# Forward pass of a two-block model mixing convolution, recurrence, mLSTM, pooling, attention

A Trainium2 kernel in Tile, and a series of changes to it. Each change is traced through the code, then its result is given.

Activations are kept as 128-partition feature chunks by 1024 tokens and worked on in halves of 512 columns. The operands of `mm3` are split, by `split` or by like code in `weight` and `norm1`, into a high and a low float32r part, and `mm3` adds three products per term into one PSUM tile on TensorE. ScalarE applies activation functions and copies, VectorE does elementwise work, GpSimd does masks and some sums, and DMAs from the Sync queue load weights and pass branch results through DRAM tiles. Tiles come from pools with a fixed number of slots per tag (`N_TMP`, `N_PS`, `N_W`, `N_ROLL`, and one slot per page tag). Tile derives all semaphores from the reads and writes of each tile, and a slot passes on once every accessor of its former tile has finished.

## The inputs

The reference program's inputs, by name, type and shape:

~~~text
x: float32 [1, 1024, 1024]
g_mix: float32 [1, 1024]
w_in: float32 [1, 1024, 7168]
b_in: float32 [1, 7168]
conv_a_w: float32 [1, 31, 1024]
conv_a_b: float32 [1, 1024]
ln_g: float32 [1, 1024]
ln_b: float32 [1, 1024]
w_a_out: float32 [1, 1024, 1024]
conv_b_w: float32 [1, 4, 1536]
conv_b_b: float32 [1, 1536]
w_rg_a: float32 [1, 16, 96, 96]
b_rg_a: float32 [1, 1536]
w_rg_x: float32 [1, 16, 96, 96]
b_rg_x: float32 [1, 1536]
lam: float32 [1, 1536]
w_b_out: float32 [1, 1536, 1024]
w_o: float32 [1, 1024, 1024]
g_mlp: float32 [1, 1024]
w_1: float32 [1, 1024, 4096]
w_2: float32 [1, 4096, 1024]
g_final: float32 [1024]
mem_2: float32 [1, 256, 1024]
norm_g_2: float32 [1, 1024]
w_in_2: float32 [1, 1024, 4616]
b_gates_2: float32 [1, 8]
conv_w_2: float32 [1, 4, 1024]
conv_b_2: float32 [1, 1024]
mlstm_norm_g_2: float32 [1, 512]
pool_w_2: float32 [1, 4, 128, 128]
pool_scale_2: float32 [1, 512]
mem_norm_g_2: float32 [1, 1024]
w_mem_kv_2: float32 [1, 1024, 1024]
w_out_2: float32 [1, 1536, 1024]
final_norm_g_2: float32 [1024]
~~~

## The kernel

This version passes the check below. Parts that the changes do not touch are left out, as marked.

~~~python
from contextlib import ExitStack
import numpy as np
import concourse.bass as bass
import concourse.tile as tile
from concourse import mybir
F32 = mybir.dt.float32
F32R = mybir.dt.float32r
AF = mybir.ActivationFunctionType
ALU = mybir.AluOpType
AX = mybir.AxisListType
P = 128
S = 1024
HALF = 512
D = 1024
EPS = 1e-6
KC = D // P
N_RNN = 16
HEAD = 96
N_MEM = 256
SCALE = 128.0 ** -0.5
V_COLS = (
    ("g_mix", 8), ("b_in", 56), ("conv_a_b", 8), ("ln_g", 8), ("ln_b", 8),
# ... lines 23 to 27 left out
V_OFF = {}
# ... lines 29 to 32 left out
V_TOTAL = _o
RNN_ORDER = np.concatenate([np.concatenate([np.arange(HEAD) + (4 * g + j) * HEAD, np.arange(32) + (4 * g + 3) * HEAD + 32 * j])
                            for g in range(4) for j in range(3)])
IN_ORDER = np.concatenate([np.arange(2048), 2048 + RNN_ORDER, 3584 + RNN_ORDER, np.arange(5120, 7168)])
class Act:
    def __init__(self, n):
        self.n = n
        self.h = {}
        self.l = {}
    def H(self, hf, k):
        return self.h[hf, k // 2][:, k % 2, :]
    def L(self, hf, k):
        return self.l[hf, k // 2][:, k % 2, :]
class Builder:
    def __init__(self, nc, tc, io, out):
        self.nc, self.tc, self.io, self.out = nc, tc, io, out
        self.n = 0
    def name(self, s):
        self.n += 1
        return f"{s}_{self.n}"
    def page(self, tag, dt=F32, shape=(P, S)):
        return self.pages.tile(list(shape), dt, tag=tag, name=self.name(tag))
    def roll(self, dt=F32, shape=(P, S)):
        return self.rolls.tile(list(shape), dt, tag="roll", name=self.name("roll"))
    def tmp(self, tag, dt=F32, shape=(P, HALF)):
        return self.tmps[tag].tile(list(shape), dt, tag=tag, name=self.name(tag))
    def load(self, src, tag="ld"):
        t = self.tmp(tag)
        self.nc.sync.dma_start(t, src)
        return t
    def small(self, shape=(P, 1), tag="small"):
        return self.smalls.tile(list(shape), F32, tag=tag, name=self.name(tag))
    def psum(self, shape=(P, HALF), tag="pm"):
        return self.psums[tag].tile(list(shape), F32, tag=tag, name=self.name(tag))
    def vec(self, name, i=0, n=1):
        o = V_OFF[name] + i
        return self.pv[:, o:o + n]
    def urgent(self):
        return self.tc.high_priority(offset=URGENT)
    def weight(self, src, cols=1024):
        nc = self.nc
        with self.tc.high_priority(offset=W_AHEAD):
            st = self.wst.tile([P, cols], F32, tag="wst", name=self.name("wst"))
            nc.sync.dma_start(st, src)
            h = self.wh.tile([P, cols], F32R, tag="wh", name=self.name("wh"))
            nc.scalar.activation(h, st, AF.Copy)
            l = self.wl.tile([P, cols], F32R, tag="wl", name=self.name("wl"))
            nc.vector.tensor_tensor(l, st, h.bitcast(F32), ALU.subtract)
        return h, l
    def mm3(self, ps, terms, ordered=False):
        n = len(terms) * 3
        i = 0
        if ordered:
            for aH, aL, bH, bL in terms:
                for a, b in ((aL, bH), (aH, bL), (aH, bH)):
                    self.nc.tensor.matmul(ps, a, b, start=i == 0, stop=i == n - 1)
                    i += 1
            return
        for aH, aL, bH, bL in terms:
            for a, b in ((aL, bH), (aH, bL)):
                self.nc.tensor.matmul(ps, a, b, start=i == 0, stop=i == n - 1)
                i += 1
        for aH, aL, bH, bL in terms:
            self.nc.tensor.matmul(ps, aH, bH, start=i == 0, stop=i == n - 1)
            i += 1
    def split(self, srcap, H, L):
        self.nc.scalar.activation(H, srcap, AF.Copy)
        self.nc.vector.tensor_tensor(L, srcap, H.bitcast(F32), ALU.subtract)
    def ct(self, w, act, hf, ordered=False):
        h, l = w
        ps = self.psum()
        self.mm3(ps, [(h[:, k * P:(k + 1) * P], l[:, k * P:(k + 1) * P], act.H(hf, k), act.L(hf, k))
                      for k in range(KC)], ordered)
        return ps
    def act_pages(self, act, hf, pr, tag):
        act.h[hf, pr] = self.page(f"{tag}h{hf}{pr}", F32R, (P, 2, HALF))
        act.l[hf, pr] = self.page(f"{tag}l{hf}{pr}", F32R, (P, 2, HALF))
    def ext_pages(self, act, hf, pr, e):
        act.h[hf, pr] = self.page(f"e{e}", F32R, (P, 2, HALF))
        act.l[hf, pr] = self.page(f"e{e + 2}", F32R, (P, 2, HALF))
    def square_sum(self, acc, x, scale=1.0, eng=None):
        nc = self.nc
        sq = self.tmp("row" if acc is None else "c", shape=(P, x.shape[-1]))
        nc.scalar.activation(sq, x, AF.Square, scale=scale)
        if acc is None:
            return sq
        (eng or nc.vector).tensor_tensor(acc, acc, sq, ALU.add)
        return acc
    def spread(self, acc, const):
        n = acc.shape[-1]
        h, l = self.tmp("c", F32R, (P, n)), self.tmp("c", F32R, (P, n))
        self.split(acc, h, l)
        ps = self.psum((P, n), "pa")
        self.nc.tensor.matmul(ps, const, l, start=True, stop=False)
        self.nc.tensor.matmul(ps, const, h, start=False, stop=True)
        return ps
    def rsqrt(self, v, eps, tag="c", out=None):
        nc, V = self.nc, self.nc.vector
        n = v.shape[-1]
        y, t = self.tmp(tag, shape=(P, n)), self.tmp(tag, shape=(P, n))
        if eps:
            nc.scalar.activation(y, v, AF.Ln, bias=self.epsc if eps == EPS else self.eps2c)
        else:
            nc.scalar.activation(y, v, AF.Ln)
        nc.scalar.activation(y, y, AF.Exp, scale=-0.5)
        if eps:
            V.scalar_tensor_tensor(t, v, eps, y, ALU.add, ALU.mult)
        else:
            V.tensor_tensor(t, v, y, ALU.mult)
        V.scalar_tensor_tensor(t, t, -0.5, y, ALU.mult, ALU.mult)
        out = y if out is None else out
        V.scalar_tensor_tensor(out, t, 1.5, y, ALU.add, ALU.mult)
        return out
    def scaled(self, act, hf, xs, g, rs, tag="act"):
        for k in range(KC):
            if k % 2 == 0:
                self.act_pages(act, hf, k // 2, tag)
            t = self.tmp("c")
            self.nc.vector.scalar_tensor_tensor(t, xs[k], g[:, k:k + 1], rs, ALU.mult, ALU.mult)
            self.split(t, act.H(hf, k), act.L(hf, k))
    def setup(self):
        nc = self.nc
        c = self.consts
        self.pv = c.tile([P, V_TOTAL], F32, name="pv")
        nc.sync.dma_start(self.pv, self.io["pv"])
        self.ident = c.tile([P, P], F32, name="ident")
# ... lines 159 to 161 left out
        self.epsc = c.tile([P, 1], F32, name="epsc")
        nc.gpsimd.memset(self.epsc, EPS)
        self.eps2c = c.tile([P, 1], F32, name="eps2c")
# ... lines 165 to 167 left out
        for n, f in (("mean_d", 1.0 / D), ("mean_h", 1.0 / P), ("ones_r", 1.0)):
            t = c.tile([P, P], F32R, name=n)
            nc.scalar.activation(t, ones, AF.Copy, scale=f)
            setattr(self, n, t)
        self.gg = c.tile([P, KC], F32, name="gg")
        nc.vector.tensor_tensor(self.gg, self.vec("g_final", 0, KC), self.vec("norm_g_2", 0, KC), ALU.mult)
    def softplus_lam(self):
# ... lines 175 to 177 left out
        def t(n):
            return c.tile([P, N_RNN], F32, name=n)
# ... lines 180 to 199 left out
    def norm1(self):
# ... lines 201 to 207 left out
        for hf in range(2):
            sl = slice(hf * HALF, (hf + 1) * HALF)
            acc = None
            for k in range(KC):
                xk = x[k][:, sl]
                nc.sync.dma_start(xk, self.io["x"][k][:, sl])
                if k % 2 == 0:
                    th, tl = (f"e{k // 2}", f"e{4 + k // 2}") if hf == 0 else (f"acth1{k // 2}", f"actl1{k // 2}")
                    self.raw.h[hf, k // 2] = self.page(th, F32R, (P, 2, HALF))
                    self.raw.l[hf, k // 2] = self.page(tl, F32R, (P, 2, HALF))
                H, L = self.raw.H(hf, k), self.raw.L(hf, k)
                nc.scalar.activation(H, xk, AF.Copy, scale=g[:, k:k + 1])
                V.scalar_tensor_tensor(L, xk, g[:, k:k + 1], H.bitcast(F32), ALU.mult, ALU.subtract)
                acc = self.square_sum(acc, xk)
            t = self.tmp("row")
            self.rsqrt(self.spread(acc, self.mean_d), EPS, out=t)
            rs.append(t)
            self.branch_a_raw(hf, rs[hf])
            if hf == 0:
                self.scaled(self.h, 0, [t[:, sl] for t in x], g, rs[0])
        self.scaled(self.h, 1, [t[:, sl] for t in x], g, rs[1])
    def branch_a_raw(self, hf, rs):
        nc, V = self.nc, self.nc.vector
        sl = slice(hf * HALF, (hf + 1) * HALF)
        for c in range(2):
            if hf == 0:
                wv = self.weight(self.io["w_in"][c])
                wg = self.weight(self.io["w_in"][8 + c])
                self.a_first[c] = (wv, wg, self.roll())
            wv, wg, u = self.a_first[c]
            psg = self.ct(wg, self.raw, hf, c == 0 and hf == 0)
            sg = self.tmp("b")
            V.tensor_tensor(sg, psg, rs, ALU.mult)
            nc.scalar.activation(sg, sg, AF.Sigmoid, bias=self.vec("b_in", 8 + c))
            psv = self.ct(wv, self.raw, hf, c == 0 and hf == 0)
            t = self.tmp("b")
            V.tensor_tensor(t, psv, rs, ALU.mult)
            V.scalar_tensor_tensor(u[:, sl], t, self.vec("b_in", c), sg, ALU.add, ALU.mult)
    def branch_a_pair(self, c0):
        nc = self.nc
        us = [self.page(f"e{4 + c}") if c < 4 else self.roll() for c in (c0, c0 + 1)]
        ws = [(self.weight(self.io["w_in"][c]), self.weight(self.io["w_in"][8 + c])) for c in (c0, c0 + 1)]
        for hf in range(2):
            sl = slice(hf * HALF, (hf + 1) * HALF)
            for c, u, (wv, wg) in zip((c0, c0 + 1), us, ws):
                psg = self.ct(wg, self.h, hf)
                sg = self.tmp("b")
                nc.scalar.activation(sg, psg, AF.Sigmoid, bias=self.vec("b_in", 8 + c))
                psv = self.ct(wv, self.h, hf)
                nc.vector.scalar_tensor_tensor(u[:, sl], psv, self.vec("b_in", c), sg, ALU.add, ALU.mult)
        for c, u in zip((c0, c0 + 1), us):
            self.uc[c] = self.page(f"e{c}")
            self.conv_a(c, u, self.uc[c])
    def conv_a(self, c, u, uc):
        V = self.nc.vector
        def w(s):
            return self.vec("conv_a_w", c * 31 + 30 - s)
        step = CONV_STEP
        for s in range(31):
            with self.tc.high_priority(offset=-step * s):
                if s == 0:
                    self.nc.scalar.activation(uc, u, AF.Identity, scale=w(0), bias=self.vec("conv_a_b", c))
                else:
                    V.scalar_tensor_tensor(uc[:, s:], u[:, :S - s], w(s), uc[:, s:], ALU.mult, ALU.add)
    def branch_b_in(self, c, j, v_d):
        nc, V = self.nc, self.nc.vector
        w = self.weight(self.io["w_in"][16 + c])
        xb = self.page("x6")
        for hf in range(2):
            ps = self.ct(w, self.h, hf)
            nc.scalar.activation(xb[:, hf * HALF:(hf + 1) * HALF], ps, AF.Identity, bias=self.vec("b_in", 16 + c))
        v = self.page("x7")
        def wt(s):
            return self.vec("conv_b_w", c * 4 + 3 - s)
        nc.scalar.activation(v, xb, AF.Identity, scale=wt(0), bias=self.vec("conv_b_b", c))
        for s in range(1, 4):
            V.scalar_tensor_tensor(v[:, s:], xb[:, :S - s], wt(s), v[:, s:], ALU.mult, ALU.add)
        for hf in range(2):
            nc.sync.dma_start(v_d[hf][32 * j:32 * j + 32, :], v[HEAD:P, hf * HALF:(hf + 1) * HALF])
        vh = self.page(f"x{j}", F32R)
        vl = self.page(f"x{3 + j}", F32R)
        self.split(v, vh, vl)
        return vh, vl
# ... lines 291 to 389 left out
    def ln_apply(self, hf):
        sl = slice(hf * HALF, (hf + 1) * HALF)
        for c in range(8):
            if c % 2 == 0:
                self.act_pages(self.u, hf, c // 2, "act")
            self.split(self.uc[c][:, sl], self.u.H(hf, c), self.u.L(hf, c))
    def mixer_in(self):
# ... lines 397 to 416 left out
        self.ln_apply(1)
    def load_split(self, act, hf, srcs, first, tag, ld="ld"):
        for i, src in enumerate(srcs):
            k = first + i
# ... lines 421 to 427 left out
    def mixer_out(self):
# ... lines 429 to 447 left out
        for pr in range(4):
# ... lines 449 to 451 left out
            for hf in range(2):
                for j, w in ((0, w0), (1, w1)):
                    c = 2 * pr + j
                    sg = self.load(self.sig_dram[8 + c][hf])
                    ps = self.psum()
                    terms = [(w[0][:, k * P:(k + 1) * P], w[1][:, k * P:(k + 1) * P], p.H(hf, k), p.L(hf, k))
                             for k in range(8)]
# ... lines 459 to 466 left out
        for hf in range(2):
            for c in range(8):
                if c % 2 == 0:
                    self.act_pages(mx, hf, c // 2, "act")
                self.split(m1[c][:, hf * HALF:(hf + 1) * HALF], mx.H(hf, c), mx.L(hf, c))
        return mx
    def load_p(self, p, hf):
        self.load_split(p, hf, [self.p_dram[c][hf] for c in range(12)], 0, "act", "a")
    def out_proj(self, mx):
        nc, V = self.nc, self.nc.vector
        self.x1 = [None] * 8
        h2 = Act(KC)
        acc = [None, None]
        for b in range(2):
            ws = [self.weight(self.io["w_o"][4 * b + i]) for i in range(4)]
            for hf in range(2):
                sl = slice(hf * HALF, (hf + 1) * HALF)
                for i in range(4):
                    c = 4 * b + i
                    if hf == 0:
                        self.x1[c] = self.page(f"x{c}")
                    xr = self.load(self.io["x"][c][:, sl])
                    ps = self.ct(ws[i], mx, hf)
                    V.tensor_tensor(self.x1[c][:, sl], ps, xr, ALU.add)
                    acc[hf] = self.square_sum(acc[hf], self.x1[c][:, sl])
                if b == 1:
                    rs = self.rsqrt(self.spread(acc[hf], self.mean_d), EPS)
                    self.scaled(h2, hf, [t[:, sl] for t in self.x1], self.vec("g_mlp", 0, KC), rs)
        return h2
    def ct4(self, w, j, act, hf, first=0):
        ps = self.psum()
        h, l = w
        self.mm3(ps, [(h[:, j * HALF + k * P:j * HALF + (k + 1) * P], l[:, j * HALF + k * P:j * HALF + (k + 1) * P],
                       act.H(hf, first + k), act.L(hf, first + k)) for k in range(4)])
        return ps
    def mlp(self, h2):
        nc, V, A = self.nc, self.nc.vector, self.nc.scalar
        h3 = Act(KC)
        for e in range(8):
            if e == 6:
                self.mem = self.mem_norm()
            f = Act(4)
            ws = [self.weight(self.io["w_1"][4 * e + i]) for i in range(4)]
            for hf in range(2):
                for pr in range(2):
                    self.ext_pages(f, hf, pr, hf * 4 + pr)
                for i in range(4):
                    ps = self.ct(ws[i], h2, hf, e == 0 and i == 0)
                    t = self.tmp("b")
                    with self.urgent():
                        A.activation(t, ps, AF.Relu)
                    t2 = self.tmp("b")
                    V.tensor_tensor(t2, t, t, ALU.mult)
                    self.split(t2, f.H(hf, i), f.L(hf, i))
            w2 = [self.weight(self.io["w_2"][4 * e + i]) for i in range(4)]
            for hf in range(2):
                sl = slice(hf * HALF, (hf + 1) * HALF)
                acc1 = acc2 = None
                for c in range(8):
                    ps = self.ct4(w2[c // 2], c % 2, f, hf)
                    x = self.x1[c][:, sl]
                    with self.urgent():
                        V.tensor_tensor(x, ps, x, ALU.add)
                    if e == 7:
                        acc1 = self.square_sum(acc1, x)
                        acc2 = self.square_sum(acc2, x, self.vec("g_final", c), nc.gpsimd)
                if e == 7:
                    V.scalar_tensor_tensor(acc2, acc1, EPS, acc2, ALU.mult, ALU.add)
                    rs = self.rsqrt(self.spread(acc2, self.mean_d), EPS * EPS)
                    self.scaled(h3, hf, [t[:, sl] for t in self.x1], self.gg, rs)
                    rs1 = self.rsqrt(self.spread(acc1, self.mean_d), EPS, out=acc1)
                    with self.tc.high_priority(offset=-LATE):
                        for c in range(8):
                            x = self.x1[c][:, sl]
                            V.scalar_tensor_tensor(x, x, self.vec("g_final", c), rs1, ALU.mult, ALU.mult)
                            nc.sync.dma_start(self.x_dram[c][hf], x)
        return h3
    def gates(self, h3):
        nc, V, A, G = self.nc, self.nc.vector, self.nc.scalar, self.nc.gpsimd
        w = self.weight(self.io["w_in_2"][32])
        gb = V_OFF["gate_b"]
        self.acol = self.consts.tile([P, 8, 4], F32, name="acol")
        last = None
        for hf in range(2):
            sl = slice(hf * HALF, (hf + 1) * HALF)
            ig, lf, y, u, z = [self.tmp("a", shape=(4, HALF)) for _ in range(5)]
            ps = self.ct(w, h3, hf)
            V.tensor_scalar(ig, ps[0:4, :], self.pv[0:4, gb:gb + 1], None, ALU.add)
            V.tensor_scalar(lf, ps[32:36, :], self.pv[32:36, gb:gb + 1], None, ALU.add)
            A.activation(y, lf, AF.Abs)
            A.activation(y, y, AF.Exp, scale=-1.0)
            V.tensor_scalar(u, y, 1.0, None, ALU.add)
            A.activation(z, u, AF.Ln)
            V.scalar_tensor_tensor(y, u, -1.0, y, ALU.add, ALU.subtract)
            A.activation(u, z, AF.Exp, scale=-1.0)
            V.tensor_tensor(u, u, y, ALU.mult)
            V.tensor_tensor(z, z, u, ALU.subtract)
            V.scalar_tensor_tensor(lf, lf, 0.0, z, ALU.min, ALU.subtract)
            V.tensor_tensor_scan(u, lf, lf, last[:, 0:1] if hf else 0.0, ALU.add, ALU.bypass)
            V.tensor_tensor(ig, ig, u, ALU.subtract)
            V.tensor_tensor_scan(y, ig, ig, last[:, 1:2] if hf else 0.0, ALU.max, ALU.max)
            if hf == 0:
                last = self.consts.tile([4, 2], F32, name="scan_last")
                V.tensor_copy(last[:, 0:1], u[:, HALF - 1:HALF])
                V.tensor_copy(last[:, 1:2], y[:, HALF - 1:HALF])
            nc.sync.dma_start(self.rows_dram[0][hf], y)
            V.tensor_tensor(u, u, y, ALU.add)
            A.activation(u, u, AF.Exp, scale=-1.0)
            nc.sync.dma_start(self.rows_dram[1][hf], u)
            pt = self.psum((P, 4, 4), "pa")
            for j in range(4):
                nc.tensor.transpose(pt[:, j, :], ig[:, j * P:(j + 1) * P], self.ident[:4, :4])
            V.tensor_copy(self.acol[:, hf * 4:hf * 4 + 4, :], pt)
    def qk_proj(self, h, h3, tags):
        nc, V, A = self.nc, self.nc.vector, self.nc.scalar
        qk = []
        for i, c in enumerate((h, 4 + h)):
            w = self.weight(self.io["w_in_2"][c])
            raw = self.roll()
            for hf in range(2):
                ps = self.ct(w, h3, hf)
                A.activation(raw[:, hf * HALF:(hf + 1) * HALF], ps, AF.Copy)
            cv = self.roll()
            def wt(s):
                return self.vec("conv_w_2", c * 4 + 3 - s)
            V.tensor_scalar(cv, raw, wt(0), self.vec("conv_b_2", c), ALU.mult, ALU.add)
            for s in range(1, 4):
                V.scalar_tensor_tensor(cv[:, s:], raw[:, :S - s], wt(s), cv[:, s:], ALU.mult, ALU.add)
            A.activation(cv, cv, AF.Silu)
            H = self.page(tags[2 * i], F32R)
            L = self.page(tags[2 * i + 1], F32R)
            self.split(cv, H, L)
            qk += [H, L]
        return qk
    def v_proj(self, hp, h3, tags):
        nc, V, A = self.nc, self.nc.vector, self.nc.scalar
        ws = [self.weight(self.io["w_v_2"][2 * hp + g]) for g in range(2)]
        vh = [self.page(t, F32R, (P, 4, 256)) for t in tags[:2]]
        vl = [self.page(t, F32R, (P, 4, 256)) for t in tags[2:]]
        for t2 in range(4):
            hf = t2 // 2
            ps = self.psum((P, 2, 256))
            for j in range(2):
                sl = slice((t2 % 2 * 2 + j) * P, (t2 % 2 * 2 + j + 1) * P)
                self.mm3(ps[:, j, :], [(h3.H(hf, k)[:, sl], h3.L(hf, k)[:, sl],
                                        ws[k // 4][0][:, (k % 4) * 256:(k % 4 + 1) * 256],
                                        ws[k // 4][1][:, (k % 4) * 256:(k % 4 + 1) * 256]) for k in range(KC)])
            o = slice(t2 % 2 * 2, t2 % 2 * 2 + 2)
            self.split(ps, vh[hf][:, o, :], vl[hf][:, o, :])
        def get(h, j):
            o = slice((h % 2) * P, (h % 2 + 1) * P)
            return vh[j // 4][:, j % 4, o], vl[j // 4][:, j % 4, o]
        return get
    def oz_proj(self, h, h3):
        A, V = self.nc.scalar, self.nc.vector
        wo = self.weight(self.io["w_in_2"][8 + h])
        wz = self.weight(self.io["w_in_2"][12 + h])
        r = []
        for hf in range(2):
            so = self.tmp("b")
            A.activation(so, self.ct(wo, h3, hf), AF.Sigmoid)
            sz = self.tmp("b")
            A.activation(sz, self.ct(wz, h3, hf), AF.Silu)
            r.append((so, sz))
        return r
    def mlstm_attn(self, h, qk, v, oz):
        nc, V, A, G = self.nc, self.nc.vector, self.nc.scalar, self.nc.gpsimd
        qH, qL, kH, kL = qk
        M = nc.tensor.matmul
        for hf in range(2):
            sl = slice(hf * HALF, (hf + 1) * HALF)
            so, sz = oz[hf]
            mb = self.tmp("row")
            nc.sync.dma_start(mb, self.rows_dram[0][hf][h:h + 1, :].partition_broadcast(P))
            num = self.psum(tag="pa")
            acc = None
            nt = 4 * hf + 4
            for j in range(nt):
                d0 = max(0, j * P - hf * HALF)
                n0 = min(d0, 256)
                tr = slice(hf * HALF + n0, (hf + 1) * HALF)
                ss = slice(j * P, (j + 1) * P)
                s = self.psum(tag="pa")
                self.mm3(s[:, n0:], [(kH[:, ss], kL[:, ss], qH[:, tr], qL[:, tr])])
                e = self.tmp("a")
                V.tensor_scalar(e[:, n0:], mb[:, n0:], self.acol[:, j, h:h + 1], 0.0, ALU.subtract, ALU.max)
                A.activation(e[:, n0:], e[:, n0:], AF.Exp, scale=-1.0)
                if j >= 4 * hf:
                    w = d0 + P - n0
                    G.affine_select(e[:, n0:n0 + w], e[:, n0:n0 + w], pattern=[[1, w]], compare_op=ALU.is_ge,
                                    fill=0.0, base=n0 - d0, channel_multiplier=-1)
                V.scalar_tensor_tensor(e[:, n0:], s[:, n0:], SCALE, e[:, n0:], ALU.mult, ALU.mult)
                pH = self.tmp("a", F32R)
                pL = self.tmp("a", F32R)
                self.split(e[:, n0:], pH[:, n0:], pL[:, n0:])
                if acc is None:
                    acc = e
                else:
                    G.tensor_tensor(acc[:, n0:], acc[:, n0:], e[:, n0:], ALU.add)
                vH, vL = v(h, j)
                M(num[:, n0:], vL, pH[:, n0:], start=j == 0, stop=False)
                M(num[:, n0:], vH, pL[:, n0:], start=False, stop=False)
                M(num[:, n0:], vH, pH[:, n0:], start=False, stop=j == nt - 1)
            em = self.tmp("row")
            nc.sync.dma_start(em, self.rows_dram[1][hf][h:h + 1, :].partition_broadcast(P))
            dd = em
            da = self.tmp("c")
            A.activation(da, self.spread(acc, self.ones_r), AF.Abs)
            V.tensor_tensor(dd, da, em, ALU.max)
            V.tensor_tensor(so, so, num, ALU.mult)
            pm = self.spread(self.square_sum(None, so), self.mean_h)
            V.scalar_tensor_tensor(dd, dd, EPS, dd, ALU.mult, ALU.mult)
            V.scalar_tensor_tensor(dd, dd, 1e38, pm, ALU.min, ALU.add)
            rs = self.rsqrt(dd, 0.0)
            V.scalar_tensor_tensor(so, so, self.vec("mlstm_norm_g_2", h), rs, ALU.mult, ALU.mult)
            V.tensor_tensor(so, so, sz, ALU.mult)
            nc.sync.dma_start(self.y_dram[h][hf], so)
    def pool_group(self, gi, h3, tags):
        nc, V, A = self.nc, self.nc.vector, self.nc.scalar
        win = 2 << gi
        w = self.weight(self.io["w_in_2"][16 + gi])
        wz = self.weight(self.io["w_in_2"][20 + gi])
        st = self.tmp("ld", shape=(P, P))
        nc.sync.dma_start(st, self.io["pool_w_2"][gi])
        wp = self.tmp("c", F32R, (P, 2, P))
        self.split(st, wp[:, 0, :], wp[:, 1, :])
        u = self.page(tags[0])
        for hf in range(2):
            ps = self.ct(w, h3, hf)
            A.activation(u[:, hf * HALF:(hf + 1) * HALF], ps, AF.Copy)
        bufs = [self.page(tags[1]), self.page(tags[2])]
        src = u
        for i in range(gi + 1):
            d = 1 << i
            dst = bufs[i % 2]
            V.tensor_copy(dst[:, :d], src[:, :d])
            V.tensor_tensor(dst[:, d:], src[:, d:], src[:, :S - d], ALU.add)
            src = dst
        pl = bufs[(gi + 1) % 2]
        V.tensor_tensor(pl[:, :win], src[:, :win], self.vec("inv_count", 0, win), ALU.mult)
        V.tensor_tensor(pl[:, :win], pl[:, :win], u[:, :win], ALU.subtract)
        V.scalar_tensor_tensor(pl[:, win:], src[:, win:], 1.0 / win, u[:, win:], ALU.mult, ALU.subtract)
        for hf in range(2):
            sl = slice(hf * HALF, (hf + 1) * HALF)
            pH = self.tmp("c", F32R)
            pL = self.tmp("c", F32R)
            self.split(pl[:, sl], pH, pL)
            psz = self.ct(wz, h3, hf)
            sz = self.tmp("b")
            A.activation(sz, psz, AF.Silu)
            ps = self.psum(tag="pa")
            self.mm3(ps, [(wp[:, 0, :], wp[:, 1, :], pH, pL)])
            V.scalar_tensor_tensor(sz, ps, self.vec("pool_scale_2", gi), sz, ALU.mult, ALU.mult)
            nc.sync.dma_start(self.y_dram[4 + gi][hf], sz)
    def mem_norm(self):
        nc, V = self.nc, self.nc.vector
        raw = []
        acc = None
        for i in range(4):
            r = self.tmp("c", shape=(P, 2, N_MEM))
            nc.sync.dma_start(r, self.io["mem_2"][i])
            raw.append(r)
            for j in range(2):
                acc = self.square_sum2(acc, r[:, j, :])
        rs = self.rsqrt(self.spread2(acc, self.mean_d), EPS, "a")
        mH = [self.roll(F32R, (P, 4, N_MEM)) for _ in range(2)]
        mL = [self.tmp("a", F32R, (P, 2, N_MEM)) for _ in range(4)]
        for k in range(KC):
            r = raw[k // 2][:, k % 2, :]
            V.scalar_tensor_tensor(r, r, self.vec("mem_norm_g_2", k), rs, ALU.mult, ALU.mult)
            self.split(r, mH[k // 4][:, k % 4, :], mL[k // 2][:, k % 2, :])
        return (lambda k: mH[k // 4][:, k % 4, :]), (lambda k: mL[k // 2][:, k % 2, :])
    def square_sum2(self, acc, x):
        sq = self.tmp("row" if acc is None else "a", shape=(P, N_MEM))
        self.nc.scalar.activation(sq, x, AF.Square)
        if acc is None:
            return sq
        self.nc.vector.tensor_tensor(acc, acc, sq, ALU.add)
        return acc
    def spread2(self, acc, const):
        h, l = self.tmp("a", F32R, (P, N_MEM)), self.tmp("a", F32R, (P, N_MEM))
        self.split(acc, h, l)
        ps = self.psum((P, N_MEM), "pa")
        self.nc.tensor.matmul(ps, const, l, start=True, stop=False)
        self.nc.tensor.matmul(ps, const, h, start=False, stop=True)
        return ps
    def mem_kv(self, mH, mL, kv_tags):
        km = [self.page(t, F32R, (P, 4, N_MEM)) for t in kv_tags[:2]]
        vm = [self.page(t, F32R, (P, 2, HALF)) for t in kv_tags[2:]]
        for h in range(4):
            w = self.weight(self.io["w_kv_k"][h])
            ps = self.psum((P, N_MEM))
            self.mm3(ps, [(w[0][:, k * P:(k + 1) * P], w[1][:, k * P:(k + 1) * P], mH(k), mL(k)) for k in range(KC)])
            self.split(ps, km[0][:, h, :], km[1][:, h, :])
        wv = [self.weight(self.io["w_kv_v"][g]) for g in range(4)]
        for t in range(2):
            ps = self.psum()
            sl = slice(t * P, (t + 1) * P)
            self.mm3(ps, [(mH(k)[:, sl], mL(k)[:, sl],
                           wv[k // 2][0][:, (k % 2) * HALF:(k % 2 + 1) * HALF],
                           wv[k // 2][1][:, (k % 2) * HALF:(k % 2 + 1) * HALF]) for k in range(KC)])
            self.split(ps, vm[0][:, t, :], vm[1][:, t, :])
        self.km, self.vm = km, vm
    def attn_proj(self, h, h3, tags):
        A, V = self.nc.scalar, self.nc.vector
        w = self.weight(self.io["w_in_2"][24 + h])
        wz = self.weight(self.io["w_in_2"][28 + h])
        qH, qL = self.page(tags[0], F32R), self.page(tags[1], F32R)
        sz = []
        for hf in range(2):
            sl = slice(hf * HALF, (hf + 1) * HALF)
            self.split(self.ct(w, h3, hf), qH[:, sl], qL[:, sl])
            z = self.tmp("b")
            A.activation(z, self.ct(wz, h3, hf), AF.Silu)
            sz.append(z)
        return qH, qL, sz
    def attn_head(self, h, pr):
        nc, V, A = self.nc, self.nc.vector, self.nc.scalar
        qH, qL, sz = pr
        for hf in range(2):
            pt = [self.psum(tag="pa") for _ in range(2)]
            for j2 in range(2):
                s = self.psum((P, 2, N_MEM), "pa")
                for j in range(2):
                    o = hf * HALF + (j2 * 2 + j) * P
                    sl = slice(o, o + P)
                    self.mm3(s[:, j, :], [(qH[:, sl], qL[:, sl], self.km[0][:, h, :], self.km[1][:, h, :])])
                mx = self.small((P, 2), "small2")
                V.tensor_reduce(mx, s, AX.X, ALU.max)
                V.tensor_scalar(mx, mx, -SCALE, None, ALU.mult)
                e = self.tmp("a", shape=(P, 2, N_MEM))
                sm = self.small((P, 2), "small2")
                for j in range(2):
                    A.activation(e[:, j, :], s[:, j, :], AF.Exp, bias=mx[:, j:j + 1], scale=SCALE, accum_out=sm[:, j:j + 1])
                V.reciprocal(sm, sm)
                for j in range(2):
                    V.tensor_scalar(e[:, j, :], e[:, j, :], sm[:, j:j + 1], None, ALU.mult)
                    for m in range(2):
                        o = (j2 * 2 + j) * P
                        nc.tensor.transpose(pt[m][:, o:o + P], e[:, j, m * P:(m + 1) * P], self.ident)
            terms = []
            for m in range(2):
                pH, pL = self.tmp("a", F32R), self.tmp("a", F32R)
                self.split(pt[m], pH, pL)
                hs = slice(h * P, (h + 1) * P)
                terms.append((self.vm[0][:, m, hs], self.vm[1][:, m, hs], pH, pL))
            ps = self.psum(tag="pa")
            self.mm3(ps, terms)
            V.tensor_tensor(sz[hf], ps, sz[hf], ALU.mult)
            nc.sync.dma_start(self.y_dram[8 + h][hf], sz[hf])
    def block2(self, h3, mem):
        E = [f"e{i}" for i in range(8)]
        X = [f"x{i}" for i in range(8)]
        self.mem_kv(*mem, E[0:4])
        cp = {h: self.attn_proj(h, h3, E[4 + h % 2 * 2:6 + h % 2 * 2]) for h in range(2)}
        self.gates(h3)
        self.attn_head(0, cp[0])
        v = self.v_proj(0, h3, X[4:8])
        cp[2] = self.attn_proj(2, h3, E[4:6])
        self.attn_head(1, cp[1])
        qk = {0: self.qk_proj(0, h3, X[0:4])}
        cp[3] = self.attn_proj(3, h3, E[6:8])
        self.attn_head(2, cp[2])
        oz = self.oz_proj(0, h3)
        self.attn_head(3, cp[3])
        self.mlstm_attn(0, qk[0], v, oz)
        qk[1] = self.qk_proj(1, h3, E[4:8])
        oz = self.oz_proj(1, h3)
        self.mlstm_attn(1, qk[1], v, oz)
        v = self.v_proj(1, h3, E[0:4])
        qk[2] = self.qk_proj(2, h3, X[0:4])
        oz = self.oz_proj(2, h3)
        self.mlstm_attn(2, qk[2], v, oz)
        qk[3] = self.qk_proj(3, h3, E[4:8])
        self.pool_group(0, h3, X[4:7])
        self.pool_group(1, h3, X[4:7])
        oz = self.oz_proj(3, h3)
        self.mlstm_attn(3, qk[3], v, oz)
        self.pool_group(2, h3, X[4:7])
        self.pool_group(3, h3, X[4:7])
    def final(self):
        nc, V, G, A = self.nc, self.nc.vector, self.nc.gpsimd, self.nc.scalar
        x = [None] * 8
        ya = [Act(8), Act(8)]
        order = (2, 1, 0)
        for i, grp in enumerate(order):
            a, first = ya[i // 2], i % 2 * 4
            for hf in range(2):
                self.load_split(a, hf, [self.y_dram[4 * grp + c][hf] for c in range(4)], first, "act")
        for i, grp in enumerate(order):
            a, first = ya[i // 2], i % 2 * 4
            ws = [self.weight(self.io["w_out_2"][grp * 4 + j]) for j in range(4)]
            for hf in range(2):
                sl = slice(hf * HALF, (hf + 1) * HALF)
                acc = None
                for c in range(8):
                    if i == 0:
                        if hf == 0:
                            x[c] = self.page(f"x{c}")
                        nc.sync.dma_start(x[c][:, sl], self.x_dram[c][hf])
                    ps = self.ct4(ws[c // 2], c % 2, a, hf, first)
                    xs = x[c][:, sl]
                    V.tensor_tensor(xs, ps, xs, ALU.add)
                    if i == 2:
                        acc = self.square_sum(acc, xs)
                if i == 2:
                    rs = self.rsqrt(self.spread(acc, self.mean_d), EPS)
                    for c in range(8):
                        xs = x[c][:, sl]
                        V.scalar_tensor_tensor(xs, xs, self.vec("final_norm_g_2", c), rs, ALU.mult, ALU.mult)
                        nc.sync.dma_start(self.out[c][:, sl], xs)
    def build(self):
        tc = self.tc
        MT = bass.MemoryType
        with (
            tc.tile_pool(name="consts", bufs=1) as self.consts,
            tc.tile_pool(name="smalls", bufs=8) as self.smalls,
            tc.tile_pool(name="wst", bufs=2) as self.wst,
            tc.tile_pool(name="wh", bufs=N_W) as self.wh,
            tc.tile_pool(name="wl", bufs=N_W) as self.wl,
            tc.tile_pool(name="pages", bufs=1) as self.pages,
            tc.tile_pool(name="rolls", bufs=N_ROLL) as self.rolls,
            ExitStack() as stack,
            tc.tile_pool(name="dram", bufs=1, space=MT.DRAM) as dram,
        ):
            self.tmps = {t: stack.enter_context(tc.tile_pool(name="tmp_" + t, bufs=n)) for t, n in N_TMP.items()}
            self.psums = {t: stack.enter_context(tc.tile_pool(name=t, bufs=n, space=MT.PSUM)) for t, n in N_PS.items()}
            def dt(n, i, shape):
                return dram.tile(list(shape), F32, tag=f"{n}{i}", name=f"{n}{i}")
            self.p_dram = [[dt("p", 2 * c + hf, (P, HALF)) for hf in range(2)] for c in range(12)]
            self.sig_dram = [[dt("sig", 2 * c + hf, (P, HALF)) for hf in range(2)] for c in range(16)]
            self.y_dram = [[dt("y", 2 * c + hf, (P, HALF)) for hf in range(2)] for c in range(12)]
            self.x_dram = [[dt("xd", 2 * c + hf, (P, HALF)) for hf in range(2)] for c in range(8)]
            self.rows_dram = [[dt("rows", 2 * i + hf, (4, HALF)) for hf in range(2)] for i in range(2)]
            self.setup()
            self.norm1()
            self.softplus_lam()
            self.mixer_in()
            mx = self.mixer_out()
            h2 = self.out_proj(mx)
            h3 = self.mlp(h2)
            self.block2(h3, self.mem)
            self.final()
W_AHEAD = 200
LATE = 400
URGENT = 300
CONV_STEP = 30
N_ROLL = 2
N_TMP = {"a": 6, "b": 4, "c": 5, "ld": 2, "row": 3}
N_PS = {"pm": 4, "pa": 4}
N_W = 4
def _ct(w):
    k, c = w.shape
    return w.reshape(k // P, P, c // P, P).transpose(2, 1, 0, 3).reshape(c // P, P, k)
def _tc(w):
    k, c = w.shape
    return w.reshape(k // 256, 2, P, c // HALF, HALF).transpose(3, 0, 2, 1, 4).reshape(-1, P, 1024)
def _ct_groups(w):
    k, c = w.shape
    return w.reshape(k // HALF, 4, P, c // 256, 2, P).transpose(0, 3, 2, 4, 1, 5).reshape(-1, P, 1024)
def _layout(a):
    o = {}
    o["x"] = a["x"].reshape(S, D).T.reshape(KC, P, S)
    o["w_in"] = _ct(a["w_in"][0][:, IN_ORDER])
    o["w_a_out"] = _ct(a["w_a_out"][0])
    wb = a["w_b_out"][0][RNN_ORDER].reshape(12, P, 4, 2, P)
    units = []
# ... lines 934 to 945 left out
    w2 = a["w_in_2"][0]
    gates = np.zeros((D, P), np.float32)
    gates[:, 0:4] = w2[:, 2560:2564]
    gates[:, 32:36] = w2[:, 2564:2568]
    o["w_in_2"] = _ct(np.concatenate([w2[:, :1024], w2[:, 1536:2560], w2[:, 2568:], gates], axis=1))
    o["w_v_2"] = w2[:, 1024:1536].reshape(2, 4, P, 2, 256).transpose(3, 0, 2, 1, 4).reshape(4, P, 1024)
    o["mem_2"] = a["mem_2"].reshape(N_MEM, 4, 2, P).transpose(1, 3, 2, 0)
# ... lines 953 to 976 left out
def trace(nc, arrays):
    io = {n: nc.dram_tensor(f"in_{n}", v.shape, F32, kind="ExternalInput").ap() for n, v in arrays.items()}
    out = nc.dram_tensor("out_0_dram", (KC, P, S), F32, kind="ExternalOutput").ap()
    with tile.TileContext(nc) as tc:
        Builder(nc, tc, io, out).build()
def kernel(**inputs):
    import concourse.bacc as bacc
    from concourse.bass_utils import run_bass_kernel_spmd
    nc = bacc.Bacc("TRN2", target_bir_lowering=False, num_devices=1, dynamic_dma_scratch_size=1024)
    arrays = _layout({n: np.asarray(v) for n, v in inputs.items()})
    trace(nc, arrays)
    r = run_bass_kernel_spmd(nc, [{f"in_{n}": v for n, v in arrays.items()}], core_ids=[0])
    return np.ascontiguousarray(np.asarray(r.results[0]["out_0_dram"]).reshape(D, S).T).reshape(1, S, D)
~~~

## The check

Each version is built for the chip and then run in the instruction-level simulator with its race detector on. The run must end, and the outputs must be finite and agree with the reference within bounds. A version can fail by a data race (a PSUM bank conflict among them), a semaphore race, a deadlock, NaN or inf, wrong values, a read of memory that it has not written, or a refusal by the build. The simulator fills memory that was never written with NaN and refuses most reads of bytes that still belong to an earlier tile. Tile gives a tile its slot at its first write; tiles of one tag take their slots in the order in which the code first writes them, while other ready work may be reordered; a deadlock over slots is found when the kernel is built.

## Change 1, to the kernel above

This one passes the check and is taken as given; some later changes start from it.

~~~diff
--- before.py
+++ after.py
@@ -493,11 +493,11 @@
                     rs = self.rsqrt(self.spread(acc[hf], self.mean_d), EPS)
                     self.scaled(h2, hf, [t[:, sl] for t in self.x1], self.vec("g_mlp", 0, KC), rs)
         return h2
-    def ct4(self, w, j, act, hf, first=0):
-        ps = self.psum()
+    def ct4(self, w, j, act, hf, first=0, cols=slice(0, HALF)):
+        ps = self.psum((P, cols.stop - cols.start))
         h, l = w
         self.mm3(ps, [(h[:, j * HALF + k * P:j * HALF + (k + 1) * P], l[:, j * HALF + k * P:j * HALF + (k + 1) * P],
-                       act.H(hf, first + k), act.L(hf, first + k)) for k in range(4)])
+                       act.H(hf, first + k)[:, cols], act.L(hf, first + k)[:, cols]) for k in range(4)])
         return ps
     def mlp(self, h2):
         nc, V, A = self.nc, self.nc.vector, self.nc.scalar
~~~

## Change 2, on top of change 1

~~~diff
--- before.py
+++ after.py
@@ -856,20 +856,25 @@
         for i, grp in enumerate(order):
             a, first = ya[i // 2], i % 2 * 4
             ws = [self.weight(self.io["w_out_2"][grp * 4 + j]) for j in range(4)]
-            for hf in range(2):
-                sl = slice(hf * HALF, (hf + 1) * HALF)
+            pieces = ((0, 0, HALF), (1, 0, HALF)) if i < 2 else ((0, 0, HALF), (1, 0, 256), (1, 256, HALF))
+            for hf, c0, c1 in pieces:
+                sl = slice(hf * HALF + c0, hf * HALF + c1)
                 acc = None
                 for c in range(8):
                     if i == 0:
                         if hf == 0:
                             x[c] = self.page(f"x{c}")
                         nc.sync.dma_start(x[c][:, sl], self.x_dram[c][hf])
-                    ps = self.ct4(ws[c // 2], c % 2, a, hf, first)
+                    ps = self.ct4(ws[c // 2], c % 2, a, hf, first, slice(c0, c1))
                     xs = x[c][:, sl]
                     V.tensor_tensor(xs, ps, xs, ALU.add)
                     if i == 2:
                         acc = self.square_sum(acc, xs)
                 if i == 2:
+                    last = c1 - c0 < HALF
+                    if last:
+                        for c in range(8 - N_POOL_END, 8):
+                            A.activation(x[c][:, sl], x[c][:, sl], AF.Copy, scale=self.vec("final_norm_g_2", c))
                     rs = self.rsqrt(self.spread(acc, self.mean_d), EPS)
                     for c in range(8):
                         xs = x[c][:, sl]
@@ -915,6 +920,7 @@
 N_TMP = {"a": 6, "b": 4, "c": 5, "ld": 2, "row": 3}
 N_PS = {"pm": 4, "pa": 4}
 N_W = 4
+N_POOL_END = 4
 def _ct(w):
     k, c = w.shape
     return w.reshape(k // P, P, c // P, P).transpose(2, 1, 0, 3).reshape(c // P, P, k)
~~~

The change splits the second half of the last `final` group into two 256-column pieces, and in them scales `x[4]` to `x[7]` by `final_norm_g_2` on ScalarE before `rs` is computed. Two things are to be checked: whether the columns that `ct4` computes match `sl` in every piece, and whether every output element is multiplied by `final_norm_g_2` exactly once.

`sl` is `slice(hf * HALF + c0, hf * HALF + c1)`, which gives columns 0 to 511, 512 to 767 and 768 to 1023. `ct4` receives `slice(c0, c1)` and takes those columns of the pages of half `hf`, so it computes the same tokens, in PSUM tiles 512, 256 and 256 wide. The columns match.

`last` is `c1 - c0 < HALF`, true for both 256-column pieces. There `A.activation(x[c][:, sl], x[c][:, sl], AF.Copy, scale=self.vec("final_norm_g_2", c))` multiplies chunks 4 to 7 in place by the gain. It follows all eight `square_sum` calls, and Tile holds this write behind their reads, so `rs` belongs to the unscaled sums.

Then `for c in range(8)` runs `V.scalar_tensor_tensor(xs, xs, self.vec("final_norm_g_2", c), rs, ALU.mult, ALU.mult)` for every chunk, with no test of `last`. Chunks 0 to 3 get the gain once. Chunks 4 to 7, features 512 to 1023, get it twice in tokens 512 to 1023. A quarter of the output is stored with the gain squared, which is wrong wherever the gain is neither 0 nor 1.

Verdict: it gives wrong values.

Result: the version gave wrong values.

~~~text
output 0 (1, 1024, 1024): relative error 5.091e-02 (under 2e-2 is asked for); farthest at (0, 939, 646): 6.541177272796631 for 4.710512161254883
~~~

## Change 3, to the kernel above

~~~diff
--- before.py
+++ after.py
@@ -702,7 +702,7 @@
             V.tensor_copy(dst[:, :d], src[:, :d])
             V.tensor_tensor(dst[:, d:], src[:, d:], src[:, :S - d], ALU.add)
             src = dst
-        pl = bufs[(gi + 1) % 2]
+        pl = src
         V.tensor_tensor(pl[:, :win], src[:, :win], self.vec("inv_count", 0, win), ALU.mult)
         V.tensor_tensor(pl[:, :win], pl[:, :win], u[:, :win], ALU.subtract)
         V.scalar_tensor_tensor(pl[:, win:], src[:, win:], 1.0 / win, u[:, win:], ALU.mult, ALU.subtract)
~~~

The change makes `pool_group` write its pooled result `pl` into the buffer that already holds the window sums, `src`, instead of into the other one of `bufs`. Two things are to be checked: whether each in-place instruction reads an element of `src` before overwriting it and no later one needs the old sum, and whether nothing depends on `bufs[1]` being written when `gi` is 0.

With `win = 2 << gi`, the first instruction multiplies `src[:, :win]` by `inv_count` into the same columns, and the second subtracts `u[:, :win]` from them. The third reads `src[:, win:]`, which neither has touched, and writes those columns. Input and output addresses coincide, so an old sum is needed only for its own result. The Trainium skill (VectorE: DVE Perf Modes) says that the mode which streams both halves of a tensor at once spends both read ports on one source. Each of these instructions has two tensor sources, so that mode is closed to them. Afterwards `split` reads only `pl`.

For `gi` 0 the loop makes one trip with `dst = bufs[i % 2]`, so `src` and `pl` are `bufs[0]`. `bufs[1]` is created but not written; Tile gives a slot at the first write, so it occupies no page, and every read of these pages goes to `u` or `bufs[0]`. For `gi` 1 to 3 the loop alternates, so `dst` differs from `src` and `bufs[1]` is written at `i` 1 before it is read.

Verdict: it passes the check.

Result: the version passed the check.

## Change 4, on top of change 1

~~~diff
--- before.py
+++ after.py
@@ -582,7 +582,7 @@
         qk = []
         for i, c in enumerate((h, 4 + h)):
             w = self.weight(self.io["w_in_2"][c])
-            raw = self.roll()
+            raw = self.page(tags[2 * i + 1])
             for hf in range(2):
                 ps = self.ct(w, h3, hf)
                 A.activation(raw[:, hf * HALF:(hf + 1) * HALF], ps, AF.Copy)
@@ -702,7 +702,7 @@
             V.tensor_copy(dst[:, :d], src[:, :d])
             V.tensor_tensor(dst[:, d:], src[:, d:], src[:, :S - d], ALU.add)
             src = dst
-        pl = bufs[(gi + 1) % 2]
+        pl = src
         V.tensor_tensor(pl[:, :win], src[:, :win], self.vec("inv_count", 0, win), ALU.mult)
         V.tensor_tensor(pl[:, :win], pl[:, :win], u[:, :win], ALU.subtract)
         V.scalar_tensor_tensor(pl[:, win:], src[:, win:], 1.0 / win, u[:, win:], ALU.mult, ALU.subtract)
@@ -817,33 +817,27 @@
     def block2(self, h3, mem):
         E = [f"e{i}" for i in range(8)]
         X = [f"x{i}" for i in range(8)]
-        self.mem_kv(*mem, E[0:4])
-        cp = {h: self.attn_proj(h, h3, E[4 + h % 2 * 2:6 + h % 2 * 2]) for h in range(2)}
-        self.gates(h3)
-        self.attn_head(0, cp[0])
-        v = self.v_proj(0, h3, X[4:8])
-        cp[2] = self.attn_proj(2, h3, E[4:6])
-        self.attn_head(1, cp[1])
-        qk = {0: self.qk_proj(0, h3, X[0:4])}
-        cp[3] = self.attn_proj(3, h3, E[6:8])
-        self.attn_head(2, cp[2])
-        oz = self.oz_proj(0, h3)
-        self.attn_head(3, cp[3])
-        self.mlstm_attn(0, qk[0], v, oz)
-        qk[1] = self.qk_proj(1, h3, E[4:8])
-        oz = self.oz_proj(1, h3)
-        self.mlstm_attn(1, qk[1], v, oz)
-        v = self.v_proj(1, h3, E[0:4])
-        qk[2] = self.qk_proj(2, h3, X[0:4])
-        oz = self.oz_proj(2, h3)
-        self.mlstm_attn(2, qk[2], v, oz)
-        qk[3] = self.qk_proj(3, h3, E[4:8])
-        self.pool_group(0, h3, X[4:7])
-        self.pool_group(1, h3, X[4:7])
-        oz = self.oz_proj(3, h3)
-        self.mlstm_attn(3, qk[3], v, oz)
-        self.pool_group(2, h3, X[4:7])
-        self.pool_group(3, h3, X[4:7])
+        cp, qk, v, oz = {}, {}, {}, {}
+        for step in BLOCK2:
+            kind, i = step[:-1], int(step[-1])
+            if kind == "kv":
+                self.mem_kv(*mem, E[0:4])
+            elif kind == "gates":
+                self.gates(h3)
+            elif kind == "proj":
+                cp[i] = self.attn_proj(i, h3, E[4 + i % 2 * 2:6 + i % 2 * 2])
+            elif kind == "mem":
+                self.attn_head(i, cp.pop(i))
+            elif kind == "v":
+                v[i] = self.v_proj(i, h3, (X[4:8], E[0:4])[i])
+            elif kind == "qk":
+                qk[i] = self.qk_proj(i, h3, (X[0:4], E[4:8])[i % 2])
+            elif kind == "oz":
+                oz[i] = self.oz_proj(i, h3)
+            elif kind == "lstm":
+                self.mlstm_attn(i, qk.pop(i), v[i // 2], oz.pop(i))
+            else:
+                self.pool_group(i, h3, [X[j] for j in POOL_PAGES[i]])
     def final(self):
         nc, V, G, A = self.nc, self.nc.vector, self.nc.gpsimd, self.nc.scalar
         x = [None] * 8
@@ -856,25 +850,43 @@
         for i, grp in enumerate(order):
             a, first = ya[i // 2], i % 2 * 4
             ws = [self.weight(self.io["w_out_2"][grp * 4 + j]) for j in range(4)]
-            for hf in range(2):
-                sl = slice(hf * HALF, (hf + 1) * HALF)
+            pieces = ((0, 0, HALF), (1, 0, HALF)) if i < 2 else ((0, 0, HALF), (1, 0, 256), (1, 256, HALF))
+            prev = None
+            for hf, c0, c1 in pieces:
+                sl = slice(hf * HALF + c0, hf * HALF + c1)
                 acc = None
                 for c in range(8):
                     if i == 0:
                         if hf == 0:
                             x[c] = self.page(f"x{c}")
                         nc.sync.dma_start(x[c][:, sl], self.x_dram[c][hf])
-                    ps = self.ct4(ws[c // 2], c % 2, a, hf, first)
+                    ps = self.ct4(ws[c // 2], c % 2, a, hf, first, slice(c0, c1))
                     xs = x[c][:, sl]
                     V.tensor_tensor(xs, ps, xs, ALU.add)
                     if i == 2:
                         acc = self.square_sum(acc, xs)
+                        if prev and c >= SHIFT:
+                            self.finish(x, c - SHIFT, *prev)
                 if i == 2:
-                    rs = self.rsqrt(self.spread(acc, self.mean_d), EPS)
-                    for c in range(8):
-                        xs = x[c][:, sl]
-                        V.scalar_tensor_tensor(xs, xs, self.vec("final_norm_g_2", c), rs, ALU.mult, ALU.mult)
-                        nc.sync.dma_start(self.out[c][:, sl], xs)
+                    if prev:
+                        for c in range(8 - SHIFT, 8):
+                            self.finish(x, c, *prev)
+                    last = hf == 1 and c1 == HALF
+                    for c in range(8 - N_POOL_END if last else 8, 8):
+                        A.activation(x[c][:, sl], x[c][:, sl], AF.Copy, scale=self.vec("final_norm_g_2", c))
+                    rs = self.tmp("row", shape=(P, c1 - c0))
+                    self.rsqrt(self.spread(acc, self.mean_d), EPS, out=rs)
+                    prev = (sl, rs, last)
+        for c in range(8):
+            self.finish(x, c, *prev)
+    def finish(self, x, c, sl, rs, last):
+        nc = self.nc
+        xs = x[c][:, sl]
+        if last and c >= 8 - N_POOL_END:
+            nc.gpsimd.tensor_tensor(xs, xs, rs, ALU.mult)
+        else:
+            nc.vector.scalar_tensor_tensor(xs, xs, self.vec("final_norm_g_2", c), rs, ALU.mult, ALU.mult)
+        nc.sync.dma_start(self.out[c][:, sl], xs)
     def build(self):
         tc = self.tc
         MT = bass.MemoryType
@@ -915,6 +927,11 @@
 N_TMP = {"a": 6, "b": 4, "c": 5, "ld": 2, "row": 3}
 N_PS = {"pm": 4, "pa": 4}
 N_W = 4
+BLOCK2 = ("kv0", "proj0", "proj1", "gates0", "mem0", "v0", "proj2", "mem1", "qk0", "proj3", "mem2", "oz0", "mem3",
+          "lstm0", "qk1", "oz1", "lstm1", "v1", "qk2", "oz2", "lstm2", "qk3", "pool0", "pool1", "pool2", "pool3", "oz3", "lstm3")
+POOL_PAGES = ((4, 5, 6), (6, 7, 4), (4, 5, 6), (0, 1, 2))
+N_POOL_END = 3
+SHIFT = 2
 def _ct(w):
     k, c = w.shape
     return w.reshape(k // P, P, c // P, P).transpose(2, 1, 0, 3).reshape(c // P, P, k)
~~~

The change puts `raw` in the page later used by `L`, pools in place, drives `block2` from a table, and delays the last scaling in `final` through `finish`. Two things are to be checked: whether every page, `raw`'s included, can be released by its former owner before its next first write, and whether each `rs` in `"row"` stays live until `finish` has used it for all eight chunks.

In `qk_proj`, `raw` and `L` share `tags[2 * i + 1]`, a page with one slot. `raw` is last read by the convolution into `cv`; `L` is first written by `self.split(cv, H, L)`, which needs `cv` finished. So `raw` is released before `L` needs the page. In `BLOCK2`, `kv0` keeps e0 to e3 until `mem3`, and `v1` follows. `proj2` follows `mem0`, `proj3` follows `mem1`, `qk1` follows `mem3`, `qk2` follows `lstm0`, and `qk3` follows `lstm1`. Pools 0 to 2 use x4 to x7 after `lstm1`, the last reader of `v0`; `pool3` uses x0 to x2 after `lstm2`. All four stand before `oz3` fills tag `"b"`.

Tag `"row"` has three slots, first written per piece as `acc`, then `rs`. A new `rs` is first written after the last read of its own `acc`, so it meets at most the previous `rs`, and three slots are enough. `finish` covers chunks 0 to 5 at `c - SHIFT`, then 6 and 7, and after the group loop all eight of the last piece. Its instructions need only `x` and `rs`, and the slot waits for all of them.

Verdict: it passes the check.

Result: the version passed the check.

## Change 5, on top of change 4

~~~diff
--- before.py
+++ after.py
@@ -865,28 +865,12 @@
                     V.tensor_tensor(xs, ps, xs, ALU.add)
                     if i == 2:
                         acc = self.square_sum(acc, xs)
-                        if prev and c >= SHIFT:
-                            self.finish(x, c - SHIFT, *prev)
                 if i == 2:
-                    if prev:
-                        for c in range(8 - SHIFT, 8):
-                            self.finish(x, c, *prev)
-                    last = hf == 1 and c1 == HALF
-                    for c in range(8 - N_POOL_END if last else 8, 8):
-                        A.activation(x[c][:, sl], x[c][:, sl], AF.Copy, scale=self.vec("final_norm_g_2", c))
-                    rs = self.tmp("row", shape=(P, c1 - c0))
-                    self.rsqrt(self.spread(acc, self.mean_d), EPS, out=rs)
-                    prev = (sl, rs, last)
-        for c in range(8):
-            self.finish(x, c, *prev)
-    def finish(self, x, c, sl, rs, last):
-        nc = self.nc
-        xs = x[c][:, sl]
-        if last and c >= 8 - N_POOL_END:
-            nc.gpsimd.tensor_tensor(xs, xs, rs, ALU.mult)
-        else:
-            nc.vector.scalar_tensor_tensor(xs, xs, self.vec("final_norm_g_2", c), rs, ALU.mult, ALU.mult)
-        nc.sync.dma_start(self.out[c][:, sl], xs)
+                    rs = self.rsqrt(self.spread(acc, self.mean_d), EPS)
+                    for c in range(8):
+                        xs = x[c][:, sl]
+                        V.scalar_tensor_tensor(xs, xs, self.vec("final_norm_g_2", c), rs, ALU.mult, ALU.mult)
+                        nc.sync.dma_start(self.out[c][:, sl], xs)
     def build(self):
         tc = self.tc
         MT = bass.MemoryType
~~~

The change removes `finish` and its delayed schedule, so that each piece of the last group in `final` is scaled on VectorE and stored directly after its `rs`, which now lives in tag `"c"`. Two things are to be checked: whether the three pieces together normalise and store every output column once, and whether the `"c"` slots suffice while `rs` is live and the next piece's squares are written.

`pieces` for `i == 2` is `((0, 0, HALF), (1, 0, 256), (1, 256, HALF))`, so `sl` covers columns 0 to 511, 512 to 767 and 768 to 1023, without gap or overlap. Each piece sets `acc = None`, and the mean square of a column runs over partitions and chunks, so cutting columns does not alter it. The eight trips over `c` multiply by the gain and `rs` in one instruction and store `self.out[c][:, sl]`. The ScalarE scaling is removed together with `finish`, so the gain enters once.

Tag `"c"` has five slots. A piece writes seven `sq` tiles, each freed by its addition into `acc` in `"row"`. Then come `h` and `l` of `spread`, freed by two matmuls, and then `y` and `t` of `rsqrt`, first written after those matmuls: two at a time, beside at most the previous piece's `rs`. Afterwards only `y`, which is `rs`, remains. Its eight readers need `x` pages and `rs`, no further slot, so they complete in any case. The next piece's squares have four slots meanwhile, and the output DMAs read `x`, not `rs`.

Verdict: it passes the check.

Result: the version passed the check.

## Change 6, to the kernel above

This one passes the check and is taken as given; a later change starts from it.

~~~diff
--- before.py
+++ after.py
@@ -245,7 +245,7 @@
             V.scalar_tensor_tensor(u[:, sl], t, self.vec("b_in", c), sg, ALU.add, ALU.mult)
     def branch_a_pair(self, c0):
         nc = self.nc
-        us = [self.page(f"e{4 + c}") if c < 4 else self.roll() for c in (c0, c0 + 1)]
+        us = [self.page(f"e{4 + c}") if c < 4 else self.page("x7") if 0 else self.roll() for c in (c0, c0 + 1)]
         ws = [(self.weight(self.io["w_in"][c]), self.weight(self.io["w_in"][8 + c])) for c in (c0, c0 + 1)]
         for hf in range(2):
             sl = slice(hf * HALF, (hf + 1) * HALF)
~~~

## Change 7, on top of change 4

~~~diff
--- before.py
+++ after.py
@@ -928,7 +928,7 @@
 N_PS = {"pm": 4, "pa": 4}
 N_W = 4
 BLOCK2 = ("kv0", "proj0", "proj1", "gates0", "mem0", "v0", "proj2", "mem1", "qk0", "proj3", "mem2", "oz0", "mem3",
-          "lstm0", "qk1", "oz1", "lstm1", "v1", "qk2", "oz2", "lstm2", "qk3", "pool0", "pool1", "pool2", "pool3", "oz3", "lstm3")
+          "lstm0", "qk1", "oz1", "lstm1", "v1", "qk2", "oz2", "pool0", "lstm2", "qk3", "pool1", "oz3", "pool2", "pool3", "lstm3")
 POOL_PAGES = ((4, 5, 6), (6, 7, 4), (4, 5, 6), (0, 1, 2))
 N_POOL_END = 3
 SHIFT = 2
~~~

The change reorders `BLOCK2`, so that `pool0` stands between `oz2` and `lstm2`, and `pool2` and `pool3` stand between `oz3` and `lstm3`. Two things are to be checked: whether the pages in `POOL_PAGES` are free of live `v` and `qk` tiles at each new position, and whether tags `"b"` and `"pa"` have slots enough for the pool groups and the `lstm` steps behind them while `oz` tiles are live.

At `pool0`, `v1` occupies e0 to e3 and `qk2` x0 to x3, while `v0` in x4 to x7 was last read by `lstm1`. `pool1` and `pool2` stay within x4 to x7, and `pool3` takes x0 to x2 after `lstm2`. The pages are free in time.

`oz3` writes two `so` and two `sz`, all four slots of `"b"`, and `lstm3` is their reader. `pool2` and `pool3` now stand between. In each half a pool group fills a `"pa"` tile `ps` by `mm3`, which does not need `sz`. Its reader, `V.scalar_tensor_tensor(sz, ps, self.vec("pool_scale_2", gi), sz, ALU.mult, ALU.mult)`, does, and `A.activation(sz, psz, AF.Silu)` waits for a `"b"` slot. Two groups of two halves leave four unread `ps`, all of `"pa"`.

The first `"pa"` tile that `lstm3` writes is `s = self.psum(tag="pa")`, behind them in the tag's order. So `s` waits for `ps`, `ps` for `sz`, `sz` for the tiles of `oz3`, and those for `lstm3`, which cannot go on without `s`. Ahead of `lstm2`, `pool0` holds only two `"pa"` slots, leaving room for `num` and one `s`.

Verdict: it deadlocks.

Result: the version deadlocked.

~~~text
DeadlockException: Deadlock detected!
Tile b_2500_16045 (needed by I-16046, InstActivation from kernel.py::716) is waiting for a slot of tag 'b' of pool 'tmp_b' (bufs=4); all of that tag's slots are held by b_2476_15827, b_2478_15854, b_2480_15881, b_2482_15908.
Tile pa_2532_16250 (needed by I-16251, InstMatmult from kernel.py::93) is waiting for a slot of tag 'pa' of pool 'pa' (bufs=4); all of that tag's slots are held by pa_2501_16047, pa_2506_16084, pa_2524_16204, pa_2529_16241.
Tile pm_2665_16665 (needed by I-16666, InstMatmult from kernel.py::93) is waiting for a slot of tag 'pm' of pool 'pm' (bufs=4); all of that tag's slots are held by pm_2499_16020, pm_2504_16057, pm_2522_16177, pm_2527_16214.
[cut]
~~~

## Change 8, on top of change 6

~~~diff
--- before.py
+++ after.py
@@ -911,8 +911,8 @@
 LATE = 400
 URGENT = 300
 CONV_STEP = 30
-N_ROLL = 2
-N_TMP = {"a": 6, "b": 4, "c": 5, "ld": 2, "row": 3}
+N_ROLL = 1
+N_TMP = {"a": 8, "b": 4, "c": 5, "ld": 2, "row": 3}
 N_PS = {"pm": 4, "pa": 4}
 N_W = 4
 def _ct(w):
~~~

The change lowers `N_ROLL` from 2 to 1 and raises the buffers of tag `"a"` from 6 to 8. Two things are to be checked: whether the pools still fit in SBUF with the larger `"a"`, and whether each tile of tag `roll` can be released before the next one's first write, in `qk_proj` with `raw` and `cv` and in `mem_norm` with the two `mH` tiles.

A `roll` tile is 1024 fp32 per partition, 4096 bytes, and so is an `mH` tile of shape `(P, 4, N_MEM)`. A tile of tag `"a"` is 512 fp32, 2048 bytes. One slot less and two more cancel, so the pools take the same space.

In `qk_proj` the first write of `cv` reads `raw`, so two `roll` tiles must live at once in one slot. But `mlp` calls `mem_norm` at `e == 6`, ahead of `block2`, and tiles of a tag are first written in code order, so `mem_norm` blocks before it.

There `self.split(r, mH[k // 4][:, k % 4, :], mL[k // 2][:, k % 2, :])` fills `mH[0]` for `k` 0 to 3, and at `k` 4 its activation first writes `mH[1]`. The only slot belongs to `mH[0]`, until its last reader in `mem_kv`. There `mm3` accumulates all eight `k` into one `ps`, and its closing `aH`, `bH` matmuls of `k` 0 to 3 follow products of `k` 4 to 7, which read `mH[1]`. So `mH[1]` waits for `mH[0]`, `mH[0]` for those matmuls, and they for `mH[1]`.

Verdict: it deadlocks.

Result: the version deadlocked.

~~~text
DeadlockException: Deadlock detected!
Tile ld_2564_16219 (needed by I-16220, InstDMACopy from kernel.py::690) is waiting for a slot of tag 'ld' of pool 'tmp_ld' (bufs=2); all of that tag's slots are held by ld_2430_15523, ld_2453_15674.
Tile roll_1600_10688 (needed by I-10706, InstActivation from kernel.py::99) is waiting for a slot of tag 'roll' of pool 'rolls' (bufs=1); all of that tag's slots are held by roll_1599_10687.
Tile wh_1854_12173 (needed by I-12174, InstActivation from kernel.py::78) is waiting for a slot of tag 'wh' of pool 'wh' (bufs=4); all of that tag's slots are held by wh_1838_12041, wh_1842_12074, wh_1846_12107, wh_1850_12140.
Tile wst_1859_12183 (needed by I-12184, InstDMACopy from kernel.py::76) is waiting for a slot of tag 'wst' of pool 'wst' (bufs=2); all of that tag's slots are held by wst_1853_12171, wst_1856_12177.
[cut]
~~~
